# A change to a kernel

A Trainium2 kernel in Tile. Each change is traced through the code before it is run; then its result is given, and at the end why.

## The inputs

From the reference program:

~~~python
D_MODEL = 2048
BATCH = 1
SEQ = 512
DEPTH = 1
SWA_Q_HEADS = 32
SWA_KV_HEADS = 4
SWA_HEAD_DIM = 64
SWA_WINDOW = 128
SWA_BLOCK = 128
ROPE_THETA = 500000.0
ROPE_DIM = SWA_HEAD_DIM // 4
DN_K_HEADS = 16
DN_V_HEADS = 32
DN_HEAD_K = 128
DN_HEAD_V = 128
DN_CONV = 4
DN_CHUNK = 64
EPS = 1e-6
SWA_Q = SWA_Q_HEADS * SWA_HEAD_DIM
SWA_KV = SWA_KV_HEADS * SWA_HEAD_DIM
DN_KEY = DN_K_HEADS * DN_HEAD_K
DN_VAL = DN_V_HEADS * DN_HEAD_V
DN_CONV_CH = 2 * DN_KEY + DN_VAL
IN_SIZES = (SWA_Q, SWA_KV, SWA_KV, SWA_Q, DN_CONV_CH, DN_VAL, DN_V_HEADS, DN_V_HEADS, D_MODEL, D_MODEL)
IN_WIDTH = sum(IN_SIZES)
kernel_name = "hybrid_swa_sink_gated_deltanet_adaln"
_drawn_inputs = setup_inputs
def setup_inputs(seed: int = 0) -> dict:
    key = jax.random.key(seed)
    ks = jax.random.split(key, 20)
    D = D_MODEL
    nrm = jax.random.normal
    x = nrm(ks[0], (BATCH, SEQ, D), jnp.float32)
    c = nrm(ks[1], (BATCH, D), jnp.float32)
    offs = jax.random.randint(ks[2], (BATCH, 1), 0, 4096, dtype=jnp.int32)
    positions = (jnp.arange(SEQ, dtype=jnp.int32)[None, :] + offs).astype(jnp.int32)
    w_ada = nrm(ks[3], (DEPTH, D, 3 * D), jnp.float32) * (0.5 * D ** -0.5)
    b_ada = nrm(ks[4], (DEPTH, 3 * D), jnp.float32) * 0.01
    norm_w = 1.0 + 0.02 * nrm(ks[5], (DEPTH, D), jnp.float32)
    w_in = nrm(ks[6], (DEPTH, D, IN_WIDTH), jnp.float32) * (D ** -0.5)
    q_norm_w = 1.0 + 0.02 * nrm(ks[7], (DEPTH, SWA_HEAD_DIM), jnp.float32)
    k_norm_w = 1.0 + 0.02 * nrm(ks[8], (DEPTH, SWA_HEAD_DIM), jnp.float32)
    sinks = nrm(ks[9], (DEPTH, SWA_Q_HEADS), jnp.float32)
    conv_w = nrm(ks[10], (DEPTH, DN_CONV, DN_CONV_CH), jnp.float32) * 0.5
    a_log = jnp.log(jax.random.uniform(ks[11], (DEPTH, DN_V_HEADS), jnp.float32, 1.0, 16.0))
    dt = jnp.exp(jax.random.uniform(ks[12], (DEPTH, DN_V_HEADS), jnp.float32,
                                    float(np.log(1e-3)), float(np.log(1e-1))))
    dt_bias = dt + jnp.log(-jnp.expm1(-dt))
    dn_norm_w = 1.0 + 0.02 * nrm(ks[13], (DEPTH, DN_HEAD_V), jnp.float32)
    w_o_swa = nrm(ks[14], (DEPTH, SWA_Q, D), jnp.float32) * (SWA_Q ** -0.5)
    w_o_dn = nrm(ks[15], (DEPTH, DN_VAL, D), jnp.float32) * (DN_VAL ** -0.5)
    w_out = nrm(ks[16], (DEPTH, D, D), jnp.float32) * (D ** -0.5)
    return {"x": x, "c": c, "positions": positions, "w_ada": w_ada, "b_ada": b_ada,
            "norm_w": norm_w, "w_in": w_in, "q_norm_w": q_norm_w, "k_norm_w": k_norm_w,
            "sinks": sinks, "conv_w": conv_w, "a_log": a_log, "dt_bias": dt_bias,
            "dn_norm_w": dn_norm_w, "w_o_swa": w_o_swa, "w_o_dn": w_o_dn, "w_out": w_out}
def setup_inputs(seed=0):
    import zlib
    import numpy as np
    out = dict(_drawn_inputs(seed))
    spreads = {}
    factors = {'b_ada': 8.0,
     'norm_w': 8.0,
     'q_norm_w': 8.0,
     'k_norm_w': 8.0,
     'sinks': 8.0,
     'a_log': 2.78,
     'dn_norm_w': 8.0}
    for name, (base, spread) in spreads.items():
        noise = np.random.default_rng([zlib.crc32(name.encode()), seed]).standard_normal(out[name].shape)
        drawn = base * np.exp(spread * noise) if base else spread * noise
        out[name] = __import__('jax').numpy.asarray(drawn.astype(out[name].dtype))
    for name, factor in factors.items():
        out[name] = (out[name] * factor).astype(out[name].dtype)
    return out
~~~

## The kernel

This version passes the check below. Parts that the changes do not touch are left out, as marked.

~~~python
import math
from contextlib import ExitStack, contextmanager, nullcontext
import concourse.bass as bass
import concourse.tile as tile
from concourse import mybir
F32 = mybir.dt.float32
F32R = mybir.dt.float32r
I32 = mybir.dt.int32
AF = mybir.ActivationFunctionType
ALU = mybir.AluOpType
AX = mybir.AxisListType
PSUM = bass.MemoryType.PSUM
DRAM = bass.MemoryType.DRAM
P = 128
T = 512
D = 2048
KT = D // P
NTB = T // P
EPS = 1e-6
KH = 16
VH = 32
QH = 32
HD = 64
NEG = -1e30
TWO_PI_HI = 6.28125
TWO_PI_MID = 0.0019350051879882812
# ... lines 27 to 32 stand in the diff
    def __init__(self, tc, a, out, dbg=None, stop=None):
        self.tc = tc
        self.nc = tc.nc
        self.a = a
        self.out = out
        self.dbg = dbg or {}
        self.stop = stop
    def dump(self, name, ap):
        if name in self.dbg:
            self.nc.sync.dma_start(out=self.dbg[name], in_=ap)
    def split(self, hi, lo, src):
        self.nc.scalar.copy(out=hi, in_=src)
        self.nc.vector.tensor_tensor(out=lo, in0=src, in1=hi.bitcast(F32), op=ALU.subtract)
    def rsqrt(self, pool, x, n, tag, bufs=None):
        nc = self.nc
        yi = pool.tile([P, n], I32, tag=tag + "y", name=tag + "y", bufs=bufs)
        t = pool.tile([P, n], F32, tag=tag + "t", name=tag + "t", bufs=bufs)
        nc.vector.tensor_scalar(out=yi, in0=x.bitcast(I32), scalar1=-0.5, scalar2=MAGIC, op0=ALU.mult, op1=ALU.add)
        y = yi.bitcast(F32)
        for _ in range(3):
            nc.vector.scalar_tensor_tensor(out=t, in0=y, scalar=-0.5, in1=y, op0=ALU.mult, op1=ALU.mult)
            nc.vector.tensor_tensor(out=t, in0=t, in1=x, op=ALU.mult)
# ... lines 55 to 61 stand in the diff
        return entry
    def beside(self, gen, rate=1.0, queue="dn"):
        self.side.setdefault(queue, []).append([gen, rate, 0.0])
# ... lines 65 to 74 stand in the diff
                e[2] += e[1]
                while e in self.slow and e[2] >= e[3]:
                    e[2] -= e[3]
                    self.step_slow(e)
        for q in list(self.side.values()):
            if not q:
                continue
            q[0][2] += q[0][1]
            while q and q[0][2] >= 1.0:
                q[0][2] -= 1.0
                if next(q[0][0], True):
                    q.pop(0)
    @contextmanager
    def behind(self):
        n, last = len(self.nc.cur_bb.bb.instructions), self.last_mm
        yield
        for i in self.nc.cur_bb.bb.instructions[n:]:
            self.tc.add_manual_dep(
                i, last.name, mybir.DependencyInfo(mybir.DependencyClass.NoSync, mybir.DependencyReason.DATA),
                reason="behind",
            )
    def in_turn(self, op):
        if self.turn is not None:
            self.tc.add_manual_dep(
                op.ins, self.turn, mybir.DependencyInfo(mybir.DependencyClass.NoSync, mybir.DependencyReason.DATA),
# ... lines 100 to 108 stand in the diff
        try:
            e[3] = next(e[0])
        except StopIteration:
            self.slow.remove(e)
    def drain_live(self):
# ... lines 114 to 120 stand in the diff
            self.step_slow(e)
    def launch(self, f):
        f()
        yield
    def drain(self, queue):
        for gen, _, _ in self.side.get(queue, []):
            for _ in gen:
                pass
        self.side[queue] = []
    def mixed(self):
        order = [("k", g) for g in range(NST, 8)]
        mb = iter(range(NFIRST, KT))
        for g in range(8, KH):
            order.append(("k", g))
            order += [("mb", next(mb)) for _ in range(1 + g % 2)]
        return order + [("mb", j) for j in mb]
    def plan(self):
        a, jobs = self.a, []
        wi = lambda name, t: jobs.append((name, a["w_ch"][t]))
        jobs += [(f"st{u}", a["w_st"][u]) for u in range(KT // 2)]
        for j in range(NFIRST):
            wi(f"mb{j}", 96 + j)
        for kind, j in self.mixed():
            wi(f"{kind}{j}", (16 if kind == "k" else 96) + j)
        ma = lambda r: [wi(f"ma{j}", 146 + j) for j in r]
        ma(range(0, 3))
        for g in range(KH):
            wi(f"q{g}", g)
            for e in (2 * g, 2 * g + 1):
                wi(f"v{e}", 32 + e)
            for e in (2 * g, 2 * g + 1):
                wi(f"z{e}", 64 + e)
        ma(range(3, 5))
        ma(range(5, 7))
        for m, (name, _, w) in enumerate(self.od_order()):
            src = a["w_od"][w] if w else self.od_d[name]
            jobs += [(f"od{m}_{b}", src[b]) for b in range(8)]
        ma(range(7, 9))
        for t in range(2):
            wi(f"ak{t}", 128 + t)
        for n in range(4):
            for j in range(4):
                wi(f"aq{4 * n + j}", 112 + 4 * n + j)
            for j in range(4):
                wi(f"ag{4 * n + j}", 130 + 4 * n + j)
        ma(range(9, 16))
        jobs += [(f"os{j}", a["w_os"][j]) for j in range(KT)]
        self.jobs = jobs
    def prime(self):
        self.job_load = self.half_split = self.half_used = 0
        self.raws, self.halves, self.due = {}, {}, []
        self.raw_in, self.wmore = {}, None
        for _ in range(2):
            self.load_job()
    def load_job(self):
        j = self.job_load
        pool = self.wmore if sum(p is self.wraw for p in self.raw_in.values()) == 2 else self.wraw
        if j < len(self.jobs) and pool:
            src = self.jobs[j][1]
            raw = pool.tile([P, 2048], F32, tag="raw", name="raw")
            self.raw_in[j] = pool
            self.nc.sync.dma_start(out=raw[:, : src.shape[-1]], in_=src)
            self.raws[j] = raw
            self.job_load += 1
    def split_half(self):
        n = self.half_split
        j = n // 2
        if j < len(self.jobs):
            w = self.jobs[j][1].shape[-1] // 2
            raw = self.raws[j]
            hi = self.whl.tile([P, 1024], F32R, tag="whi", name="whi")
            lo = self.whl.tile([P, 1024], F32R, tag="wlo", name="wlo")
            self.split(hi[:, :w], lo[:, :w], raw[:, (n % 2) * w : (n % 2 + 1) * w])
            self.halves[n] = (hi, lo)
            self.half_split += 1
            if n % 2:
                del self.raws[j], self.raw_in[j]
                self.due.append(self.load_job)
    def half(self, name):
        n = self.half_used
        assert self.jobs[n // 2][0] == name, (self.jobs[n // 2][0], name)
        while self.half_split <= n:
            self.split_half()
        return self.halves.pop(n)
    def half_done(self):
        self.half_used += 1
        self.due.append(self.split_half)
    def weight_tick(self):
        due, self.due = self.due, []
        for f in due:
            f()
    def mm3(self, ps, w, x, first, last):
        nc = self.nc
        (wh, wl), (xh, xl) = w, x
        nc.tensor.matmul(ps, lhsT=wh, rhs=xh, start=first, stop=False)
        nc.tensor.matmul(ps, lhsT=wh, rhs=xl, start=False, stop=False)
        self.last_mm = nc.tensor.matmul(ps, lhsT=wl, rhs=xh, start=False, stop=last).ins
    def channel_tile(self, name, xh=None, xl=None):
        xh, xl = (self.hh, self.hl) if xh is None else (xh, xl)
        ps = self.pmm.tile([P, T], F32, tag="mm", name="mm")
        for kt in range(KT):
            if kt % 8 == 0:
                hi, lo = self.half(name)
            s = slice((kt % 8) * P, (kt % 8) * P + P)
            self.mm3(ps, (hi[:, s], lo[:, s]), (xh[:, kt, :], xl[:, kt, :]), kt == 0, kt == KT - 1)
            if kt % 2:
                self.pump()
            if kt % 8 == 7:
                self.half_done()
        return ps
    def merge_gate(self, name, j, dst):
        ps = self.channel_tile(f"{name}{j}")
        th = self.gwk.tile([P, T], F32, tag="mth", name="mth")
        self.nc.scalar.activation(th, ps, AF.Tanh, scale=0.5)
        def store():
            self.nc.sync.dma_start(out=dst[j], in_=th)
            yield
# ... lines 238 to 244 stand in the diff
            self.const = es.enter_context(tc.tile_pool(name="const", bufs=1))
            self.dram = es.enter_context(tc.tile_pool(name="scratch", bufs=1, space=DRAM))
            self.dnc_es = ExitStack()
            self.dnc = self.dnc_es.enter_context(tc.tile_pool(name="dnc", bufs=1, side="right"))
            self.v_d = self.dram.tile([2, P, T], F32, name="v_d")
            self.hpool = es.enter_context(tc.tile_pool(name="h", bufs=1))
            hh = self.hh = self.hpool.tile([P, KT, T], F32R, name="hh")
            hl = self.hl = self.hpool.tile([P, KT, T], F32R, name="hl")
            self.wraw = es.enter_context(tc.tile_pool(name="wraw", bufs=2, reuse_waits="tile"))
            self.whl = es.enter_context(tc.tile_pool(name="whl", bufs=3, reuse_waits="tile"))
            self.side, self.live, self.slow = {}, [], []
            self.hold, self.keep_order, self.turn = 0, False, None
            self.od_d = {n: self.dram.tile([8, P, 2048], F32, name=f"od_{n}") for n in ("m7", "m5", "m6", "m4")}
            self.plan()
            self.psc_es = ExitStack()
            self.psc = self.psc_es.enter_context(tc.tile_pool(name="psc", bufs=4, space=PSUM, reuse_waits="tile"))
            with ExitStack() as st:
                self.startup(st)
            if self.stop == "startup":
                return
            self.ma_d = self.dram.tile([KT, P, T], F32, name="ma_d")
            self.mb_d = self.dram.tile([KT, P, T], F32, name="mb_d")
            self.ao_d = self.dram.tile([KT, P, T], F32, name="ao_d")
            self.yb_d = self.dram.tile([KT, P, T], F32, name="yb_d")
            self.gate_d = self.dram.tile([D], F32, name="gate_d")
            self.deltanet()
            self.psc_es.close()
            self.dnc_es.close()
            if self.stop == "deltanet":
                return
            self.y_d = self.dram.tile([KT, P, T], F32, name="y_d")
            self.branch_b()
            if self.stop == "branch_b":
                return
            self.attention()
            if self.stop == "attention":
                return
            self.finish()
    def consts(self):
        nc, a, const = self.nc, self.a, self.const
        def load(name, shape, src, dt=F32):
            t = const.tile(shape, dt, name=name)
            nc.sync.dma_start(out=t, in_=src)
            return t
        self.cT = load("cT", [P, KT], a["c"])
        self.ident = load("ident", [P, P], a["k_ident"])
        yield
        self.ones = const.tile([P, P], F32, name="ones")
        nc.vector.memset(self.ones, 1.0)
        self.b_ada = load("b_adaT", [P, 48], a["b_ada"])
        self.norm_w = load("norm_wT", [P, KT], a["norm_w"])
        yield
        self.convh = self.dnc.tile([P, 64, 4], F32, name="convh")
        nc.sync.dma_start(out=self.convh, in_=a["conv_w"])
        nc.vector.tensor_scalar(out=self.convh, in0=self.convh, scalar1=0.5, scalar2=None, op0=ALU.mult)
        self.dnw = load("dnw", [P, 1], a["dn_norm_w"])
        self.dnwh = const.tile([P, 1], F32, name="dnwh")
        nc.vector.tensor_scalar(out=self.dnwh, in0=self.dnw, scalar1=0.5, scalar2=None, op0=ALU.mult)
        yield
    def startup(self, st):
        tc, nc, a, const = self.tc, self.nc, self.a, self.const
        sp = st.enter_context(tc.tile_pool(name="st1", bufs=1, reuse_waits="tile"))
        s2 = st.enter_context(tc.tile_pool(name="st2", bufs=2, reuse_waits="tile"))
        pa = st.enter_context(tc.tile_pool(name="st_acc", bufs=1, space=PSUM, reuse_waits="tile"))
        acc, loads = {}, {}
        def load_ada(kt):
            for j in range(2):
                wa = s2.tile([P, D], F32, tag="wa", name="wa", bufs=6)
                nc.sync.dma_start(out=wa, in_=a["w_ada_ss"][kt, j])
                loads[kt, j] = wa
        consts = self.consts()
        next(consts)
        xts = []
        for tb in range(NTB):
            xt = s2.tile([P, D], F32, tag="wa", name="xt", bufs=6)
            nc.sync.dma_start(out=xt, in_=a["x"][tb * P : (tb + 1) * P, :])
            xts.append(xt)
# ... lines 322 to 326 left out
        self.sc = const.tile([P, KT], F32, name="silu_c")
        nc.vector.scalar_tensor_tensor(out=self.sc, in0=th, scalar=1.0, in1=ch, op0=ALU.add, op1=ALU.mult)
# ... lines 329 to 334 left out
        nc.vector.tensor_copy(out=scr, in_=self.sc.unsqueeze(2).to_broadcast([P, KT, 32]))
        scb = sp.tile([P, D], F32, name="silu_cb")
        for q in range(4):
            ps = self.psc.tile([P, 4, P], F32, tag="sc", name="cbp")
            for c in range(4):
                w = self.sc[:, 4 * q + c : 4 * q + c + 1].to_broadcast([P, P])
                nc.tensor.matmul(ps[:, c, :], lhsT=w, rhs=self.ident, start=True, stop=True)
# ... lines 342 to 392 left out
        for tb in range(NTB):
# ... lines 394 to 400 left out
            nc.vector.tensor_scalar(out=dg, in0=self.ident, scalar1=r, scalar2=None, op0=ALU.mult)
            for q in range(4):
                i = n % 7
                ps = pa.tile([P, 4, P], F32, tag=f"x{i}", name="xtp") if i < 3 else self.psc.tile([P, 4, P], F32, tag="sc", name="xtp")
                for c in range(4):
                    nc.tensor.matmul(ps[:, c, :], lhsT=xt[:, (4 * q + c) * P : (4 * q + c + 1) * P], rhs=dg, start=True, stop=True)
                dst = xnT[:, 4 * q : 4 * q + 4, tb * P : (tb + 1) * P]
                if q % 2:
                    nc.vector.tensor_copy(out=dst, in_=ps)
                else:
                    nc.scalar.copy(out=dst, in_=ps)
# ... lines 412 to 423 left out
        self.acc_k = [self.psc.tile([P, T], F32, tag="sc", name=f"k{n}") for n in range(NST)]
# ... lines 425 to 446 left out
    def gates(self, sp):
        nc, a, dnc = self.nc, self.a, self.dnc
        pt = self.ptp
        bd = sp.tile([P, NTB, 2 * VH], F32, name="bd")
        S = [P, NTB, VH]
        self.sums = sp.tile([P, 4, P], F32, name="sums")
# ... lines 453 to 458 left out
        pb = pt.tile([P, NTB, 2 * VH], F32, tag="tp", name="pb")
        for c in range(NTB):
            nc.tensor.transpose(pb[:, c, :], self.ba[:, c * P : (c + 1) * P], self.ident[: 2 * VH, : 2 * VH])
# ... lines 462 to 487 left out
        pg = pt.tile([P, 4, P], F32, tag="tp", name="pg")
# ... lines 489 to 507 left out
        for src, dst in ((G, self.g_rows), (EG, self.eg_rows), (beta, self.b_rows)):
            yield 1
            pr = pt.tile([VH, T], F32, tag="tp", name="pr")
            for c in range(NTB):
                nc.tensor.transpose(pr[:, c * P : (c + 1) * P], src[:, c, :], self.ident)
            rows = sp.tile([VH, T], F32, tag="rows", name="rows", bufs=2)
            nc.vector.tensor_copy(out=rows, in_=pr)
            nc.sync.dma_start(out=dst, in_=rows)
# ... lines 516 to 532 left out
    def deltanet(self):
# ... lines 534 to 543 left out
        with ExitStack() as ps:
            self.pmm = ps.enter_context(tc.tile_pool(name="pmm", bufs=2, space=PSUM, reuse_waits="tile"))
            self.ptp = ps.enter_context(tc.tile_pool(name="ptp", bufs=2, space=PSUM, reuse_waits="tile"))
# ... lines 547 to 579 left out
            with ExitStack() as sb:
                wk = sb.enter_context(tc.tile_pool(name="dnB", bufs=2, reuse_waits="tile"))
                self.tt = []
                for n in range(4):
                    t = wk.tile([P, NTB, P], F32, tag=f"tt{n}", name=f"tt{n}", bufs=1)
                    nc.gpsimd.memset(t[HD:P, :, 0:HD], 0.0)
                    self.tt.append(t)
                self.wmore = sb.enter_context(tc.tile_pool(name="wmore", bufs=1, reuse_waits="tile"))
                self.load_job()
                for g in range(KH):
# ... lines 590 to 593 left out
                    if g == 8:
                        self.drain_slow(s1)
                        es1.close()
                        late = ps.enter_context(tc.tile_pool(name="late", bufs=1, side="right", reuse_waits="tile"))
                        self.beside(self.ordered(self.gate(late)), 0.125, "gate")
# ... lines 599 to 606 left out
    def ordered(self, gen):
        for _ in range(1000):
            with self.behind():
                if next(gen, self) is self:
# ... lines 611 to 645 left out
    def keys(self, wk, g, ps):
# ... lines 647 to 650 left out
        pt = self.ptp.tile([P, T], F32, tag="tp", name="ptk")
        self.transpose4(pt, lambda c: y[:, c * P : (c + 1) * P])
        ss = self.sumsq(wk, pt)
# ... lines 654 to 660 left out
        for c in range(NTB):
            nc.scalar.activation(k[:, c, :], pt[:, c * P : (c + 1) * P], AF.Copy, scale=rk[:, c : c + 1])
# ... lines 663 to 665 left out
        pt = self.ptp.tile([P, T], F32, tag="tp", name="ptkT")
        self.transpose4(pt, lambda c: k[:, c, :])
        nc.sync.dma_start(out=self.k_d[g], in_=k.rearrange("p c d -> p (c d)"))
        kT = wk.tile([P, T], F32, tag="kT", name="kT")
        nc.scalar.copy(out=kT, in_=pt)
        yield 2
        pk = self.ptp.tile([P, NTB, P], F32, tag="tp", name="pkk")
# ... lines 673 to 689 left out
        self.keys_done.append(g)
    def sumsq(self, wk, pt):
        ss = wk.tile([P, NTB], F32, tag="ss", name="ss")
        for c in range(NTB):
            junk = wk.tile([P, P], F32, tag="junk", name="junk", bufs=1)
            self.nc.scalar.activation(junk, pt[:, c * P : (c + 1) * P], AF.Square, accum_out=ss[:, c : c + 1])
# ... lines 696 to 730 left out
        while b not in self.solve_in:
            yield 1.0
        A, bet = self.solve_in[b]
        nb = wk.tile([P, HD], F32, tag=f"nbet{b}", name="nbet", bufs=1)
        eng.tensor_scalar(out=nb, in0=bet, scalar1=-1.0, scalar2=None, op0=ALU.mult)
        for q in range(4):
            s = slice(q * 16, (q + 1) * 16)
            eng.tensor_tensor(out=A[:, s], in0=A[:, s], in1=nb.unsqueeze(1).to_broadcast([P, 16, HD]), op=ALU.mult)
            yield 1.2
        eng.memset(A.rearrange("u j i -> u (j i)")[:, 0 : HD * HD : HD + 1], 1.0)
        for m in range(1, HD - 1):
            n = HD - 1 - m
            yield 0.1 + 0.00115 * m * n
            tmp = wk.tile([P, 1024], F32, tag=f"atmp{b}", name="atmp", bufs=1)
            t = tmp[:, : m * n].rearrange("p (j i) -> p j i", j=m)
            eng.tensor_tensor(
                out=t,
                in0=A[:, m : m + 1, m + 1 :].to_broadcast([P, m, n]),
                in1=A[:, :m, m : m + 1].to_broadcast([P, m, n]),
                op=ALU.mult,
            )
            yield 0.1 + 0.00115 * m * n
            eng.tensor_tensor(out=A[:, :m, m + 1 :], in0=A[:, :m, m + 1 :], in1=t, op=ALU.add)
        rows = self.ta_d[b].rearrange("h c i j -> (h c) (i j)")
        tmp = wk.tile([P, 1024], F32, tag=f"atmp{b}", name="atmp", bufs=1)
        for q in range(8):
            t = tmp[:HD, q % 2 * 512 : q % 2 * 512 + 512]
            nc.scalar.copy(
                out=t.rearrange("p (i j) -> p i j", j=HD), in_=A[:HD, :, q * 8 : (q + 1) * 8].rearrange("u j i -> u i j")
            )
            yield 1.0
            nc.sync.dma_start(out=rows[:, q * 512 : (q + 1) * 512], in_=t)
        for q in range(4):
            yield 1.2
            s = slice(q * 16, (q + 1) * 16)
            eng.tensor_tensor(out=A[:, s], in0=A[:, s], in1=bet[:, s].unsqueeze(2).to_broadcast([P, 16, HD]), op=ALU.mult)
            if q % 2 == 0:
                continue
            yield 1.5
            s = slice((q - 1) * 16, (q + 1) * 16)
            for k2 in range(2):
                u = slice(k2 * HD, (k2 + 1) * HD)
                nc.sync.dma_start(
                    out=self.ts_d[b, k2].rearrange("h c j i -> (h c) j i")[:, s], in_=A[u, s]
                )
    def heads(self, wk, g):
        st = {"z": []}
        self.go(self.queries(wk, g, self.channel_tile(f"q{g}"), st), 0)
        for e in range(2):
            self.go(self.values(wk, g, e, self.channel_tile(f"v{2 * g + e}"), st), 0)
        for e in range(2):
            self.go(self.zgate(wk, self.channel_tile(f"z{2 * g + e}"), st), 0)
    def zgate(self, wk, ps, st):
        nc = self.nc
        zh = wk.tile([P, T], F32, tag="z", name="zh", bufs=2)
        nc.scalar.activation(zh, ps, AF.Copy, scale=self.dnwh)
        th = wk.tile([P, T], F32, tag="th", name="zth")
        nc.scalar.activation(th, ps, AF.Tanh, scale=0.5)
        yield 1
        nc.vector.scalar_tensor_tensor(out=zh, in0=th, scalar=1.0, in1=zh, op0=ALU.add, op1=ALU.mult)
        st["z"].append(zh)
    def values(self, wk, g, e, ps, st):
        nc = self.nc
        y = wk.tile([P, T], F32, tag="y", name="yv", bufs=3)
        yield from self.conv(wk, ps, 32 + 2 * g + e, y)
        yield 2
        pt = self.ptp.tile([P, T], F32, tag="tp", name="ptv")
        self.transpose4(pt, lambda c: y[:, c * P : (c + 1) * P])
        vt = wk.tile([P, NTB, P], F32, tag="vt", name="vt", bufs=3)
        nc.scalar.copy(out=vt.rearrange("p c d -> p (c d)"), in_=pt)
        st[f"v{e}"] = vt
    def queries(self, wk, g, ps, st):
        nc = self.nc
        sl = lambda c: slice(c * P, (c + 1) * P)
        q = wk.tile([P, T], F32, tag="y", name="yq", bufs=3)
        yield from self.conv(wk, ps, g, q)
# ... lines 807 to 813 stand in the diff
        yield 3
        epsq = wk.tile([P, NTB], F32, tag="epsq", name="epsq")
        nc.vector.tensor_scalar(out=epsq, in0=ss, scalar1=EPS, scalar2=EPS * P, op0=ALU.add, op1=ALU.mult)
        yield 1
        for e in range(2):
            self.decay_mask(M[e], 2 * g + e)
        ta = wk.tile([P, NTB, HD], F32, tag="ta", name="ta", bufs=1)
        lab = wk.tile([P, NTB, HD], F32, tag="lab", name="lab", bufs=1)
        ts1 = wk.tile([P, NTB, HD], F32, tag="ts1", name="ts1", bufs=1)
        qd, TT = [], []
        for e in range(2):
            h = 2 * g + e
            qe = wk.tile([P, NTB, P], F32, tag="qe", name="qe", bufs=2)
            nc.sync.dma_start(out=qe.rearrange("p c i -> p (c i)"), in_=self.eg_rows[h].partition_broadcast(P))
            qd.append(qe)
            b, hl = h // 16, h % 16
            t = self.tt[h % 4]
            for k2 in range(2):
                s = slice(k2 * HD, (k2 + 1) * HD)
                nc.sync.dma_start(out=t[s, :, s], in_=self.ts_d[b, k2, hl].rearrange("c j i -> j c i"))
            s = slice(e * HD, (e + 1) * HD)
            nc.sync.dma_start(out=ta[s], in_=self.ta_d[b, hl].rearrange("c i j -> i c j"))
            nc.sync.dma_start(out=lab[s], in_=self.lab_d[h])
            if e:
                nc.sync.dma_start(out=ts1[0:HD], in_=self.ts_d[b, 1, hl].rearrange("c j i -> j c i"))
            TT.append(t)
        yield 3
        for e in range(2):
            nc.scalar.activation(M[e], M[e], AF.Exp)
        k = wk.tile([P, NTB, P], F32, tag="k", name="k")
        nc.sync.dma_start(out=k.rearrange("p c d -> p (c d)"), in_=self.k_d[g])
        yield 1
# ... lines 846 to 852 stand in the diff
        for e in range(2):
            nc.vector.tensor_tensor(out=M[e], in0=pqk, in1=M[e], op=ALU.mult)
        yield 2
        py = self.ptp.tile([P, NTB, HD], F32, tag="tp", name="py")
        own = [slice(0, HD), slice(HD, P)]
        for c in range(NTB):
            for e in range(2):
# ... lines 860 to 867 stand in the diff
        for e in range(2):
            nc.vector.tensor_tensor(
                out=TT[e][0:HD, :, HD:P],
                in0=pu[e][0:HD],
                in1=self.neg_beta[0:HD, :, 2 * g + e].unsqueeze(2).to_broadcast([HD, NTB, HD]),
                op=ALU.mult,
            )
        yield 2
        while "v1" not in st:
            yield 1
        yield 2
        yield from self.scan(wk, g, k, kT, TT, qd, M, epsq, st)
    def scan(self, wk, g, k, kT, TT, qd, M, epsq, st):
        nc = self.nc
        sl = lambda c: slice(c * P, (c + 1) * P)
        v = [st["v0"], st["v1"]]
        osb = wk.tile([P, 2, NTB, P], F32, tag="osb", name="osb", bufs=1)
        osq = wk.tile([P, 2, NTB], F32, tag="osq", name="osq")
        S = None
        for c in range(NTB):
            if c:
                pp = self.psc.tile([P, 2, P], F32, tag="sc", name="pp")
                nc.tensor.matmul(pp, lhsT=kT[:, sl(c)], rhs=S, start=True, stop=True)
                r = wk.tile([P, 2, P], F32, tag="r", name="r", bufs=1)
                for e in range(2):
                    nc.vector.scalar_tensor_tensor(
                        out=r[:, e, :], in0=pp[:, e, :], scalar=self.neg_eg[:, c, 2 * g + e : 2 * g + e + 1],
                        in1=v[e][:, c, :], op0=ALU.mult, op1=ALU.add,
                    )
                yield 2
            pv = self.psc.tile([P, 2, P], F32, tag="sc", name="pv")
            for e in range(2):
                nc.tensor.matmul(pv[:, e, :], lhsT=TT[e][:, c, :], rhs=r[:, e, :] if c else v[e][:, c, :], start=True, stop=True)
            vn = wk.tile([P, 2, P], F32, tag="vn", name="vn", bufs=2)
            nc.scalar.copy(out=vn, in_=pv)
            yield 1
            if c < NTB - 1:
                vs = wk.tile([P, 2, P], F32, tag="vs", name="vs", bufs=1)
                for e in range(2):
                    nc.vector.tensor_scalar(
                        out=vs[:, e, :], in0=vn[:, e, :], scalar1=self.kd[:, c, 2 * g + e : 2 * g + e + 1],
                        scalar2=None, op0=ALU.mult,
                    )
            yield 1
            po = self.psc.tile([P, 2, P], F32, tag="sc", name="po")
            if c < NTB - 1:
                pd = self.psc.tile([P, 2, P], F32, tag="sc", name="pd")
                nc.tensor.matmul(pd, lhsT=k[:, c, :], rhs=vs, start=True, stop=True)
# ... lines 916 to 922 stand in the diff
                nc.scalar.activation(junk, po[:, e, :], AF.Square, accum_out=osq[:, e, c : c + 1])
            if c < NTB - 1:
                Sn = wk.tile([P, 2, P], F32, tag="S", name="S", bufs=2)
                if c == 0:
                    nc.vector.tensor_copy(out=Sn, in_=pd)
                else:
                    for e in range(2):
                        nc.vector.scalar_tensor_tensor(
                            out=Sn[:, e, :], in0=S[:, e, :], scalar=self.egl[:, c, 2 * g + e : 2 * g + e + 1],
                            in1=pd[:, e, :], op0=ALU.mult, op1=ALU.add,
                        )
                S = Sn
                yield 2
        yield 2
        z = st["z"]
        while len(z) < 2:
            yield 1
        self.hold = 6
        ms = wk.tile([P, 2, NTB], F32, tag="ms", name="ms")
        for e in range(2):
            nc.vector.scalar_tensor_tensor(
                out=ms[:, e, :], in0=osq[:, e, :], scalar=1.0 / P, in1=epsq, op0=ALU.mult, op1=ALU.add
            )
        ro = self.rsqrt(wk, ms.rearrange("p e c -> p (e c)"), 2 * NTB, "ro")
        yield 1
        for e in range(2):
            of = osb[:, e]
            nc.vector.tensor_tensor(
# ... lines 951 to 960 stand in the diff
        nc = self.nc
        TT, STT = nc.vector.tensor_tensor, nc.vector.scalar_tensor_tensor
        lo, hi = slice(0, 256), slice(256, 512)
        TT(out=s[:, 0], in0=z[0][:, hi], in1=z[1][:, hi], op=ALU.subtract)
        STT(out=s[:, 1], in0=s[:, 0], scalar=-1.0, in1=z[0][:, lo], op0=ALU.mult, op1=ALU.subtract)
        TT(out=s[:, 2], in0=z[0][:, lo], in1=z[0][:, hi], op=ALU.add)
        STT(out=s[:, 3], in0=s[:, 1], scalar=-1.0, in1=z[1][:, lo], op0=ALU.mult, op1=ALU.subtract)
        yield 4
        for q, src in ((slice(0, 1), z[0][:, lo].unsqueeze(1)), (slice(1, 3), z[1].rearrange("p (q t) -> p q t", q=2)), (slice(3, 7), s)):
            nc.sync.dma_start(out=self.oq_d[q, g // 2].rearrange("q p k t -> p q k t")[:, :, g % 2, :], in_=src)
    def branch_b(self):
        tc, nc, a = self.tc, self.nc, self.a
        with ExitStack() as es:
            self.pmm = es.enter_context(tc.tile_pool(name="pmmb", bufs=6, space=PSUM, reuse_waits="tile"))
            self.ptp = es.enter_context(tc.tile_pool(name="ptpb", bufs=2, space=PSUM, reuse_waits="tile"))
            wk = es.enter_context(tc.tile_pool(name="bwk", bufs=2, reuse_waits="tile"))
            self.gwk = es.enter_context(tc.tile_pool(name="gwkb", bufs=1, reuse_waits="tile"))
            k1 = wk.tile([P, 2, 2, T], F32, name="k1", bufs=1)
            k5 = wk.tile([P, 2, 2, T], F32, name="k5", bufs=1)
            order = self.od_order()
            raws, parts, c = {}, {}, {}
            def load(u):
                if u < 56:
                    raws[u] = wk.tile([P, 2, 256], F32, tag="oraw", name="oraw", bufs=4)
                    nc.sync.dma_start(out=raws[u], in_=self.oq_d[order[u // 8][1], u % 8])
            def split(u):
                if u < 56:
                    parts[u] = [wk.tile([P, 2, 256], F32R, tag="o" + x, name="o" + x, bufs=8) for x in "hl"]
                    self.split(*parts[u], raws.pop(u))
                    load(u + 4)
            def evict(name, n, t, ps):
                TT = nc.vector.tensor_tensor
                u1, u5 = k1[:, n, t], k5[:, n, t]
                if name in ("m1", "m5"):
                    nc.scalar.copy(out=u1 if name == "m1" else u5, in_=ps)
                    return
                if name == "m6":
                    TT(out=u1, in0=ps, in1=u1, op=ALU.add)
                    TT(out=u5, in0=u1, in1=u5, op=ALU.add)
                    return
                r = c[t] = wk.tile([P, T], F32, tag="c", name="c", bufs=6)
                if name == "m2":
                    TT(out=r, in0=ps, in1=u1, op=ALU.add)
                elif name == "m7":
                    TT(out=u1, in0=ps, in1=u1, op=ALU.add)
                    TT(out=r, in0=ps, in1=u5, op=ALU.add)
                elif name == "m4":
                    TT(out=r, in0=ps, in1=u1, op=ALU.subtract)
                else:
                    nc.vector.scalar_tensor_tensor(out=r, in0=ps, scalar=-1.0, in1=u5, op0=ALU.mult, op1=ALU.subtract)
                if t:
                    half, side = {"m2": (0, 0), "m7": (1, 1), "m4": (1, 0), "m3": (0, 1)}[name]
                    self.go(self.od_store(wk, half, 8 * side + 4 * n, (c[0], c[1])), 2)
            for u in range(4):
                load(u)
            for j in range(3):
                for u in (2 * j, 2 * j + 1):
                    split(u)
                if j < 2:
                    self.merge_gate("ma", 5 + j, self.ma_d)
            for m, (name, _, _) in enumerate(order):
                ps = {}
                for kt in range(KT):
                    u = 8 * m + kt // 2
                    if kt % 2 == 0:
                        split(u + 6)
                    oh, ol = parts[u]
                    hi, lo = self.half(f"od{m}_{kt // 2}")
                    for n in range(2):
                        w = slice(n * T, n * T + T)
                        for t in range(2):
                            if kt == 0:
                                ps[n, t] = self.pmm.tile([P, T], F32, tag="mm", name="od")
                            x = (oh[:, kt % 2, t * P : t * P + P], ol[:, kt % 2, t * P : t * P + P])
                            self.mm3(ps[n, t], x, (hi[:, w], lo[:, w]), kt == 0, kt == KT - 1)
# ... lines 1036 to 1044 left out
    def od_store(self, wk, half, j, c):
# ... lines 1046 to 1048 left out
        for q in range(2):
            t = wk.tile([P, 2, 256], F32, tag="bth", name="bth", bufs=3)
            nc.sync.dma_start(out=t, in_=self.mb_d[j + 2 * q : j + 2 * q + 2].rearrange("j p t -> p j t")[:, :, tsl])
            mb.append(t)
        yield 4
        for q in range(2):
            pt = self.ptp.tile([P, 2, 256], F32, tag="tp", name="pty")
            for i in range(2):
                for t in range(2):
                    s = slice((2 * q + i) * P, (2 * q + i) * P + P)
                    nc.tensor.transpose(pt[:, i, t * P : t * P + P], c[t][:, s], self.ident)
            yield 1
            y = wk.tile([P, 2, 256], F32, tag="yb", name="yb", bufs=3)
            nc.vector.scalar_tensor_tensor(out=y, in0=mb[q], scalar=1.0, in1=pt, op0=ALU.add, op1=ALU.mult)
# ... lines 1063 to 1106 left out
    def attention(self):
        tc, nc, a = self.tc, self.nc, self.a
        with ExitStack() as es:
            self.pmm = es.enter_context(tc.tile_pool(name="pmma", bufs=2, space=PSUM, reuse_waits="tile"))
            self.ptp = es.enter_context(tc.tile_pool(name="ptpa", bufs=2, space=PSUM, reuse_waits="tile"))
            self.psS = es.enter_context(tc.tile_pool(name="pS", bufs=3, space=PSUM, reuse_waits="tile"))
            self.gwk = es.enter_context(tc.tile_pool(name="gwka", bufs=1, reuse_waits="tile"))
            self.psO = es.enter_context(tc.tile_pool(name="pO", bufs=1, space=PSUM, reuse_waits="tile"))
# ... lines 1115 to 1121 left out
            for i in range(2):
                t = keep.tile([P, T], F32, name=f"partner{i}")
                nc.gpsimd.memset(t, 0.0)
                self.partner.append(t)
# ... lines 1126 to 1154 left out
    def value_tokens(self, t, i):
        pt = self.ptp.tile([P, NTB, P], F32, tag="tp", name="ptva")
        for c in range(NTB):
            self.nc.tensor.transpose(pt[:, c, :], t[:, c * P : (c + 1) * P], self.ident)
        self.nc.vector.tensor_copy(out=self.vtok_a[:, :, i * P : (i + 1) * P], in_=pt)
        yield
    def key_pair(self, rwk, t, ps, blk, kw, kd):
# ... lines 1162 to 1167 left out
        pss = self.ptp.tile([P, T], F32, tag="tp", name="kss")
# ... lines 1169 to 1179 left out
    def group(self, wk, kd, n, blk, mask, sink, qw):
        nc = self.nc
        qs, sqs = [], []
        for p in range(4):
# ... lines 1184 to 1189 left out
            sqs.append(sq)
            qs.append(q)
# ... lines 1192 to 1198 left out
    def out_gate(self, wk, ps, sg, done):
# ... lines 1200 to 1205 left out
        done.append(1)
    def scales(self, wk, sqs, blk, rs):
        nc = self.nc
        pt = self.ptp.tile([P, T], F32, tag="tp", name="qss")
        for c in range(NTB):
            sl = slice(c * P, (c + 1) * P)
            for p in range(4):
                nc.tensor.matmul(pt[32 * p : 32 * p + 32, sl], lhsT=blk[:, 48:80], rhs=sqs[p][:, sl], start=True, stop=True)
        sb = wk.tile([P, T], F32, tag="th", name="ssb", bufs=1)
        nc.vector.tensor_copy(out=sb, in_=pt)
        yield 2
        pt = self.ptp.tile([P, NTB, P], F32, tag="tp", name="pss")
        for c in range(NTB):
            nc.tensor.transpose(pt[:, c, :], sb[:, c * P : (c + 1) * P], self.ident)
        ss = wk.tile([P, NTB, 8], F32, tag="ss", name="ss")
        nc.vector.tensor_scalar(
            out=ss.rearrange("p c (q e) -> p c q e", e=2), in0=pt.rearrange("p c (q r) -> p c q r", r=32)[:, :, :, 0:32:16],
# ... lines 1223 to 1225 left out
    def attend(self, wk, kd, n, mask, sink, qs, rs, sg, done):
        nc = self.nc
        ao = wk.tile([P, 4, T], F32, tag="ao", name="ao", bufs=1)
        for i in range(NTB):
# ... lines 1230 to 1235 left out
            for pp in range(2):
                tl = []
                for e in range(2):
                    ps = self.psS.tile([P, 2, 2 * P], F32, tag="S", name="S")
                    t = wk.tile([P, 2, 2 * P], F32, tag="sm", name="sm", bufs=5)
                    tl.append((ps, t))
# ... lines 1242 to 1280 left out
            for kb in kbs:
                for e in range(2):
                    pt = self.ptp.tile([P, T], F32, tag="tp", name="pP")
                    self.transpose4(pt, lambda p: sm[2 * p + e][:, kb * P : (kb + 1) * P])
                    pT = wk.tile([P, T], F32, tag="pT", name="pT", bufs=4)
                    if e:
                        nc.scalar.copy(out=pT, in_=pt)
                    else:
                        nc.vector.tensor_copy(out=pT, in_=pt)
                    pTs[e, kb] = pT
                yield 2
            po = self.psO.tile([P, 4, P], F32, tag="O", name="O")
            for p in range(4):
                for kb in kbs:
                    for e in range(2):
                        nc.tensor.matmul(
                            po[e * HD : (e + 1) * HD, p, :],
# ... lines 1298 to 1302 left out
            nc.vector.tensor_tensor(out=ao[:, :, isl], in0=po, in1=sg[:, :, isl], op=ALU.mult)
# ... lines 1304 to 1372 left out
    def out_load(self):
        j = self.wnext
        if j < 28:
            n, m, i = j // 14, j // 2 % 7, j % 2
            name, _, q = self.out_order()[m]
# ... lines 1378 to 1382 left out
    def output(self, es, wk, A):
# ... lines 1384 to 1398 left out
        for _ in range(2):
# ... lines 1400 to 1406 left out
        def columns(n, c, t, src, sign, x=None):
            csl = slice(c * 1024 + n * T, c * 1024 + n * T + T)
            nc.vector.scalar_tensor_tensor(out=src, in0=src, scalar=sign, in1=gt[:, c, :], op0=ALU.mult, op1=ALU.mult)
            dst = self.out[t * P : (t + 1) * P, csl]
            if x is None:
                nc.gpsimd.dma_start(out=dst, in_=src, accum_op=ALU.add)
            else:
                nc.vector.tensor_tensor(out=src, in0=src, in1=x, op=ALU.add)
                nc.sync.dma_start(out=dst, in_=src)
# ... lines 1416 to 1452 left out
        for i, (n, m, p) in enumerate(items):
            name, s, _ = order[m]
# ... lines 1455 to 1472 left out
            if p == 3:
                todo.append((n, name))
        for f in todo:
            evict(*f)
    def gate(self, wk):
# ... lines 1478 to 1485 left out
        for i in range(2 * KT):
            yield
            s = self.sc[:, i // 2 : i // 2 + 1]
# ... lines 1489 to 1495 left out
        for c in range(4):
# ... lines 1497 to 1499 left out
            ps = self.ptp.tile([P, T], F32, tag="tp", name="pgate")
# ... lines 1501 to 1577 left out
~~~

## The check

Each version is built for the chip and then run in the instruction-level simulator with its race detector on. The run must end, and the outputs must be finite and agree with the reference within bounds. A version can fail by a data race, a semaphore race, a deadlock, NaN or inf, wrong values, a read of memory that it has not written, or a refusal by the build. The simulator fills memory that was never written with NaN and refuses most reads of bytes that still belong to an earlier tile. Tile gives a tile its slot at its first write; tiles of one tag take their slots in the order in which the code first writes them, while other ready work may be reordered; a deadlock over slots is found when the kernel is built. The race detector takes semaphore waits and drains, with what follows from them, as order. Queue order serves between TensorE's matmuls and transposes, except in the row-tile case below; on another engine it does not order a compute instruction's write after an earlier compute instruction's read, whatever the distance. It also counts as data races, when nothing orders them, two engines on one PSUM bank and 32-partition quadrant, reads included; two matmuls from different row tiles of one tiling mode into one bank and quadrant; and two Pool instructions in which different Q7 cores both read or both write the same 16 partitions, the cores being counted from each operand's start partition. A wait on an engine's compute instruction covers its earlier compute instructions. Most reads of SBUF or PSUM bytes last written under another tensor's name are refused, padding included.

## Change 1, to the kernel above

~~~diff
--- before.py
+++ after.py
@@ -27,6 +27,7 @@
 TWO_PI_LO = 3.0199159819567e-07
 MAGIC = float(0x5F3759DF)
 NST = 4
+JOIN = 100
 NFIRST = 3
 STW = 320 + NST * P
 class Layer:
@@ -55,7 +56,7 @@
             self.chain = nc.vector.scalar_tensor_tensor(out=y, in0=t, scalar=1.5, in1=y, op0=ALU.add, op1=ALU.mult)
         return y
     def go(self, gen, delay=1):
-        self.live.append([gen, delay])
+        self.live.append([gen, delay, 0])
     def paced(self, gen, budget):
         entry = [gen, budget, 0.0, 0.0]
         self.slow.append(entry)
@@ -65,10 +66,17 @@
     def pump(self):
         self.weight_tick()
         with self.behind() if self.keep_order else nullcontext():
+            self.small = None
+            late = [e for e in self.live if e[2]]
             for e in list(self.live):
-                e[1] -= 1
-                if e[1] <= 0:
-                    self.step(e)
+                if e not in late:
+                    e[1] -= 1
+                    if e[1] <= 0:
+                        self.step(e)
+            for e in late:
+                e[2] -= 1
+                if self.small or not e[2]:
+                    self.step_joined(e)
         held, self.hold = self.hold > 0, max(self.hold - 1, 0)
         with self.behind():
             for e in [] if held else list(self.slow):
@@ -100,9 +108,20 @@
                 reason="in turn",
             )
         self.turn = op.ins.name
+    def step_joined(self, e):
+        n, first = len(self.nc.cur_bb.bb.instructions), self.small
+        self.step(e)
+        for i in self.nc.cur_bb.bb.instructions[n:] if first else []:
+            if i.engine == mybir.EngineType.PE:
+                self.tc.add_manual_dep(
+                    i, first, mybir.DependencyInfo(mybir.DependencyClass.NoSync, mybir.DependencyReason.DATA), reason="join"
+                )
     def step(self, e):
+        e[2] = 0
         try:
             e[1] = next(e[0]) or 1
+            if e[1] >= JOIN:
+                e[1], e[2] = 1, e[1] - JOIN + 1
         except StopIteration:
             self.live.remove(e)
     def step_slow(self, e):
@@ -114,7 +133,7 @@
         while self.live:
             for e in list(self.live):
                 e[1] -= 1
-                if e[1] <= 0:
+                if e[1] <= 0 or e[2]:
                     self.step(e)
     def drain_slow(self, e):
         while e in self.slow:
@@ -238,7 +257,7 @@
         self.go(store(), 2)
     def transpose4(self, dst, src_cols):
         for c in range(4):
-            self.nc.tensor.transpose(dst[:, c * P : (c + 1) * P], src_cols(c), self.ident)
+            self.small = self.nc.tensor.transpose(dst[:, c * P : (c + 1) * P], src_cols(c), self.ident).ins.name
     def build(self):
         tc, nc, a = self.tc, self.nc, self.a
         with ExitStack() as es:
@@ -807,7 +826,8 @@
         M = [self.decay_load(wk, 2 * g + e) for e in range(2)]
         kT = wk.tile([P, T], F32, tag="kT", name="kT")
         nc.sync.dma_start(out=kT, in_=self.kT_d[g])
-        yield 2
+        yield 1
+        yield JOIN + 1
         pt = self.ptp.tile([P, T], F32, tag="tp", name="ptq")
         self.transpose4(pt, lambda c: q[:, sl(c)])
         ss = self.sumsq(wk, pt)
@@ -846,7 +866,7 @@
         for e in range(2):
             qf = qd[e].rearrange("p c i -> p (c i)")
             self.in_turn(nc.gpsimd.tensor_tensor(out=qf, in0=qf, in1=q, op=ALU.mult))
-        yield 1
+        yield JOIN + 4
         pqk = self.ptp.tile([P, NTB, P], F32, tag="tp", name="pqk")
         for c in range(NTB):
             nc.tensor.matmul(pqk[:, c, :], lhsT=kT[:, sl(c)], rhs=q[:, sl(c)], start=True, stop=True)
@@ -860,8 +880,10 @@
                 nc.tensor.matmul(py[own[1 - e], c, :], lhsT=lab[own[e], c, :], rhs=ta[own[e], c, :], start=True, stop=True)
         Y = wk.tile([P, NTB, HD], F32, tag="Y", name="Y", bufs=1)
         nc.vector.tensor_copy(out=Y, in_=py)
-        yield 2
-        pu = [self.ptp.tile([P, NTB, HD], F32, tag="tp", name="pu") for _ in range(2)]
+        yield 1
+        yield JOIN + 3
+        pu = self.ptp.tile([P, 2, NTB, HD], F32, tag="tp", name="pu")
+        pu = [pu[:, 0], pu[:, 1]]
         for c in range(NTB):
             nc.tensor.matmul(pu[0][0:HD, c, :], lhsT=Y[HD:P, c, :], rhs=TT[0][HD:P, c, HD:P], start=True, stop=True)
             nc.tensor.matmul(pu[1][0:HD, c, :], lhsT=Y[0:HD, c, :], rhs=ts1[0:HD, c, :], start=True, stop=True)
@@ -916,7 +938,8 @@
             for e in range(2):
                 if c:
                     nc.tensor.matmul(po[:, e, :], lhsT=qd[e][:, c, :], rhs=S[:, e, :], start=True, stop=False)
-                nc.tensor.matmul(po[:, e, :], lhsT=M[e][:, c, :], rhs=vn[:, e, :], start=c == 0, stop=True)
+                m = nc.tensor.matmul(po[:, e, :], lhsT=M[e][:, c, :], rhs=vn[:, e, :], start=c == 0, stop=True)
+                self.small = m.ins.name
             nc.scalar.copy(out=osb[:, :, c, :], in_=po)
             for e in range(2):
                 junk = wk.tile([P, P], F32, tag="junk", name="junk", bufs=1)
@@ -951,10 +974,11 @@
                 out=of, in0=of, in1=ro[:, e * NTB : (e + 1) * NTB].unsqueeze(2).to_broadcast([P, NTB, P]), op=ALU.mult
             )
         yield 2
+        pts = [self.ptp.tile([P, T], F32, tag="tp", name="pto") for _ in range(2)]
         for e in range(2):
-            pt = self.ptp.tile([P, T], F32, tag="tp", name="pto")
-            self.transpose4(pt, lambda c: osb[:, e, c, :])
-            nc.vector.tensor_tensor(out=z[e], in0=pt, in1=z[e], op=ALU.mult)
+            self.transpose4(pts[e], lambda c: osb[:, e, c, :])
+        for e in range(2):
+            nc.vector.tensor_tensor(out=z[e], in0=pts[e], in1=z[e], op=ALU.mult)
             yield 1
         yield from self.head_sums(g, z, osb.rearrange("p e c i -> p (e c i)").rearrange("p (q t) -> p q t", q=4))
     def head_sums(self, g, z, s):
~~~

### Trace

1. Hunks, in order.
- `JOIN = 100`: a new constant.
- `go`: each `live` entry gains a third field, `e[2] = 0`.
- `pump`: resets `self.small`, steps ordinary entries first, then the `late` ones through `step_joined`.
- `step_joined` and `step`: NoSync edges from PE instructions to `first`; a yield of `JOIN` or more becomes a countdown.
- `drain_live`: also steps entries with `e[2]` set.
- `transpose4`: records the name of the last transpose.
- `queries`: yields before `ptq` and before `pqk` change.
- `queries`: two `tp` tiles `pu` of `[P, NTB, HD]` become one tile `[P, 2, NTB, HD]` in `ptp` (PSUM, bufs 2).
- `scan`: records the name of the `po` matmul.
- `scan` end: both `pto` tiles (tag `tp`) are transposed before either multiply.

2. Countdown. Can a generator stall? `yield JOIN + 1` gives `e[1] = 101`, so `e[1], e[2] = 1, 2`. The next pump places the entry in `late` and sets `e[2] = 1`; it steps if `self.small` is set. Otherwise the following pump reaches `e[2] = 0` and `not e[2]` steps it. `JOIN + 4` gives 5 and `JOIN + 3` gives 4, with the same count down. `step` clears `e[2]` first, and `drain_live` steps such entries at once. Every such entry advances within five pumps.

`if e not in late` compares lists; the generators differ, so only the entry itself matches. `pump` sets `self.small` before reading it, and `transpose4` only assigns. No attribute is missing.

3. Manual edges. Can they close a cycle? `first` names an instruction traced earlier in the same pump, either a transpose or a `po` matmul. The edges run from later PE instructions back to it, in trace direction, in the same form as `in_turn`, which passes a name string. An edge with the trace cannot by itself oppose a data edge. Slot waits are counted in step 4.

4. Slots of `tp` (two). Is a third tile first written before the reader of a held tile is traced?
- `ptq`: `sumsq` follows the transposes in the same step.
- `pqk`: the printed readers `in0=pqk` follow, with part of the span between them unprinted.
- `py`: `tensor_copy(out=Y, in_=py)` is in the same step.
- `pu`: it took two slots and now takes one, which eases pressure.
- `pts`: both are written in one step and hold both slots. `pts[0]` is read in that step, then `yield 1`, then `pts[1]` is read. During the yield `values` may write `ptv`. It takes the slot of `pts[0]`, whose reader is already traced, and its `scalar.copy` follows at once. `ptq` of the next head group could come next and need the slot of `pts[1]`. That slot's reader needs only its transposes and `z[1]`, both earlier. The old code held the e=0 tile only inside its step and held nothing across the yield, so this hold is new. The reader is on VectorE and does not depend on the later PE tiles.

The bodies of `gate` and `ordered`, which also use `tp`, are left out. From the printed lines no cycle is formed.

5. `pts` data. `lambda c: osb[:, e, c, :]` is called inside the same trip of the loop, so e=0 fills `pts[0]` and e=1 fills `pts[1]`. Both halves of `osb` were scaled by `ro` before `yield 2`. Each tile is 512 × 4 B = 2 KiB, one bank apiece, and two live tiles do not share a bank. The multiply on `pts[0]` and the transposes into `pts[1]` therefore touch different banks. This hunk gives the same values as before.

6. Moved yields and SBUF tags. The shifts in `queries` move allocation by a few pumps against `values`, `zgate` and the previous `scan`. Tags of one buffer (`ta`, `lab`, `ts1`, `Y`) are allocated and read inside one generator in unchanged order. `self.tt[h % 4]` alternates between head groups: g=0 uses 0 and 1, g=1 uses 2 and 3, g=15 uses 2 and 3. The added delay is at most a few pumps, and a `channel_tile` pumps 8 times with five tiles per group. `while "v1" not in st` still guards the scan. Tile tracks these reads and writes, so the order is held by its waits.

7. Size of the merged `pu`. It has 2 × 4 × 64 = 512 fp32 per partition, which is 2048 B, exactly one bank. `pu[0]` is bytes 0–1023 and `pu[1]` bytes 1024–2047. The old tiles were 1024 B each, padded to a bank each. The slot size of `tp` was already 2 KiB, so space does not grow and the build has no reason to refuse it.

8. Written-bits in the merged bank. Every matmul has `start=True, stop=True`, and none accumulates. A start clears bits over the bank and leaves data in place, as the Trainium skill, "PSUM — Partial Sum Buffer", states. The reads `pu[e][0:HD]` cover all 4 × 64 columns of partitions 0–63, each one written. The bits lose nothing here.

9. Row tiles into that bank. The loop issues:
- `matmul(pu[0][0:HD, c, :], lhsT=Y[HD:P, c, :], rhs=TT[0][HD:P, c, HD:P])`
- `matmul(pu[1][0:HD, c, :], lhsT=Y[0:HD, c, :], rhs=ts1[0:HD, c, :])`

The Trainium skill, "TensorE: Matmul & The Clock Gate", states that the row position comes from the start partition of the operands and the column position from the start partition of the output. The first matmul has K=64, M=64 at row 64, column 0. The second has K=64, M=64 at row 0, column 0. The tiling mode is the same and the row tiles differ.

Trips:
- c=0: row 64 writes bytes 0–255, row 0 writes bytes 1024–1279.
- c=1: bytes 256–511 and 1280–1535.
- c=3: bytes 768–1023 and 1792–2047.

All of these land on partitions 0–63, quadrants 0 and 1, of one bank.

Does anything order them? Both wait on the copy into `Y` and on their DMAs, but neither waits on the other. Between two TensorE instructions there is queue order only, and the check does not accept that across row tiles. The `step_joined` edges are NoSync and point at `first`, not between this pair. The same PSUM page states that different row tiles may not access one bank at once, and that disjoint columns of one bank and quadrant still collide. The separate tiles of the old code put the two row tiles in different banks, and the merge removes that separation. This is a bank conflict between row tiles, met at g=0, c=0.

10. Comparison with `py`. It also has two row tiles in one tile, but `py[own[1 - e], c, :]` sends row 0 to partitions 64–127 and row 64 to partitions 0–63. Those are different quadrants, which the check's rule does not count. `pu` has both outputs on `0:HD`, so that exemption does not reach it.

11. Readers of `pu`. Both multiplies are on VectorE, with one PSUM input each, and Tile serialises two engines on one bank within a tensor. Nothing further arises there.

12. Weighing. The conflict of step 9 is structural: it appears on every schedule, in the first head group. A slot deadlock from the hold in step 4 would be met earlier, at the build, but the printed lines show no cycle. Values, space and initialisation close cleanly. The forecast is that the kernel builds and the race detector reports the two `pu` matmuls from rows 64 and 0 in one bank and quadrant.

Verdict before the run: it fails with a data race (chance of passing: 6 in 100).

### Result

The version failed with a data race.

~~~text
PsumBankConflict: PSUM bank conflict (core 0): PE WRITE(pu_5044) and the earlier PE WRITE(pu_5044) both use PSUM bank 7, partitions 0-31, and nothing orders them: the earlier instruction is PE instruction #2493 and engine PE is only synchronized with PE instructions through #2458. PSUM collision: two Tensor Engine matmuls from different row tiles (stationary operands at SBUF partitions 64 and 0, tiling mode 64x64) write the same PSUM bank quadrant (partitions 0-63 and 0-63) without ordering. The PE array runs different row tiles of one tiling mode concurrently; on trn2 this is NRT error 1004 (PSUM_COLLISION) at 4 or more fp32 columns per matmul and silently wrong sums at 1-2 columns.
Prior Instruction I-5045 :  PE Matmult wait:S[DVE_49]>=698 out=[dt.float32@pu_5044_set:[[512, 64], [1, 64]]] in=[dt.float32@tt0_4606_set+32832:[[512, 64], [1, 64]], dt.float32@Y_4987_set+16384:[[256, 64], [1, 64]]] start_tensor_calc=True stop_tensor_calc=True tile_size=(64, 64) tile_position=(64, 0) 
Current Instruction I-5046 :  PE Matmult wait:S[DMAHW7_49]>=624 out=[dt.float32@pu_5044_set+256:[[512, 64], [1, 64]]] in=[dt.float32@ts1_4838_set:[[256, 64], [1, 64]], dt.float32@Y_4987_set:[[256, 64], [1, 64]]] start_tensor_calc=True stop_tensor_calc=True tile_size=(64, 64) tile_position=(0, 0) 
~~~

## Trying a fix

Step 9 found this fault: Matmults I-5045 (tile_position (64, 0)) and I-5046 (tile_position (0, 0)) both write pu_5044, bank 7, partitions 0-63, 256 bytes apart. PE is synchronized only through #2458, before #2493. The merged `pu` tile is at fault; giving each of its two row tiles its own bank, as two `tp` tiles do, separates them.

~~~diff
--- before.py
+++ after.py
@@ -883,6 +883,5 @@
         yield 1
         yield JOIN + 3
-        pu = self.ptp.tile([P, 2, NTB, HD], F32, tag="tp", name="pu")
-        pu = [pu[:, 0], pu[:, 1]]
+        pu = [self.ptp.tile([P, NTB, HD], F32, tag="tp", name="pu") for _ in range(2)]
         for c in range(NTB):
             nc.tensor.matmul(pu[0][0:HD, c, :], lhsT=Y[HD:P, c, :], rhs=TT[0][HD:P, c, HD:P], start=True, stop=True)
~~~

Two live `tp` tiles occupy different banks, so the row-64 and row-0 matmuls no longer meet. Space stays at two one-bank slots, and both readers follow in the same step. The new risk is a slot deadlock: `pu` again needs both slots, while `pts[1]` is now held across a yield. Its reader needs no later `tp` tile in the printed lines, so a cycle looks unlikely. The joined yields stay and could expose another fault. Chance of passing: 83 in 100.

The patched version passed the check.

The pass confirms that separate banks remove the conflict and that the build finds no slot deadlock with `pts[1]` held across `yield 1`; the patched version was not run on a chip. The try's "256 bytes apart" is false: `+256` counts fp32 elements, so the outputs lie 1024 bytes apart. The patch cures the fault by separation: it puts no wait between the two matmuls. It gives up the merged tile, so `pu` again takes both `tp` slots, and keeps the joined yields.

## Why change 1 failed

The rule is in the message and in the Trainium skill, "PSUM — Partial Sum Buffer": different row tiles of one tiling mode may not write one bank and quadrant at once, and software must order them.

Before the change, `for _ in range(2)` gave each row tile its own tile and so its own bank. A chip would be harmed too: each matmul writes 64 fp32 columns, and the page records error 1004 at 4 or more.

The trace in hindsight. Step 9 decided it, resting on the 2048 B size from step 7, and it holds. Two remarks in step 4 are false. It calls part of the span after `pqk` unprinted, yet lines 846 to 852 stand in the diff and the readers `in0=pqk` follow directly in the listing. It also says that the bodies of `gate` and `ordered` are left out, yet both are printed in part, and the printed lines show a `tp` tile in `gate` (`pgate`) and none in `ordered`. Neither remark bears on the verdict.

Step 4 left open what the unprinted parts of `gate` and `ordered` do. The patched version built with `pts[1]` still held across `yield 1` and with `pu` back on two `tp` slots, which settles that neither causes a slot deadlock. It also keeps the `step_joined` edges and the moved yields, so the doubts of steps 3 to 6 are closed for the check. The trace named no second fault, and none showed.

To carry over. When PSUM tiles are merged into one bank, list the stationary operand's start partition and the output partitions of every matmul that writes it. Two row tiles of one tiling mode that write the same quadrant of that bank need separate banks, outputs in different quadrants, or a wait or an explicit drain that orders them.
